# A change to a kernel

A Trainium2 kernel in raw Bass. Each change is traced through the code before it is run; then its result is given, and at the end why.

## The inputs

From the reference program:

~~~python
D_MODEL = 2048
BATCH = 1
SEQ = 256
DEPTH = 1
MIX_WIDTH = D_MODEL
MLA_WIDTH = D_MODEL // 2
HGRN_WIDTH = MIX_WIDTH - MLA_WIDTH
MLA_HEADS = 8
MLA_V_DIM = MLA_WIDTH // MLA_HEADS
MLA_NOPE_DIM = 128
MLA_ROPE_DIM = 64
MLA_Q_RANK = D_MODEL // 4
MLA_KV_RANK = D_MODEL // 8
ROPE_BASE = 10000.0
Q_BLOCK = 128
HGRN_HEADS = 8
HGRN_KEY_DIM = 128
HGRN_VAL_DIM = HGRN_WIDTH // HGRN_HEADS
HGRN_QK_WIDTH = HGRN_HEADS * HGRN_KEY_DIM
HGRN_CHUNK = 64
D_FF = 4 * D_MODEL
NORM_EPS = 1e-6
N_MOD = 6
IN_WIDTH = MLA_Q_RANK + MLA_KV_RANK + MLA_ROPE_DIM + 3 * HGRN_QK_WIDTH + 2 * HGRN_WIDTH
GRID_W = 64
WIN_R = 8
WIN_C = 16
ATTN_HEADS = 8
HEAD_DIM = 128
D_ATTN = ATTN_HEADS * HEAD_DIM
D_CONV = D_MODEL // 2
CONV_WIDTH = 31
CONV_PAD = CONV_WIDTH // 2
D_FF_2 = -(-8 * D_MODEL // (3 * 256)) * 256
EPS = 1e-6
IN_SPLITS = [D_ATTN, D_ATTN, D_ATTN, D_CONV, D_CONV, D_MODEL, D_MODEL]
N_IN = sum(IN_SPLITS)
_drawn_inputs = setup_inputs
def setup_inputs(seed=0):
    out = dict(first_inputs(seed))
    for name, value in second_inputs(seed + 1).items():
        if name != "x":
            out[name + "_2"] = value
    return out
def setup_inputs(seed=0):
    import zlib
    import numpy as np
    out = dict(_drawn_inputs(seed))
    spreads = {}
    factors = {'post_mix_g': 2.77,
     'pre_mlp_g': 2.831,
     'post_mlp_g': 2.819,
     'q_norm_g': 8.0,
     'kv_norm_g': 5.683,
     'hgrn_norm_g': 12.739,
     'hgrn_lb_logits_fwd': 3.093,
     'hgrn_lb_logits_bwd': 3.414,
     'rpb_2': 2.677,
     'conv_ln_b_2': 3.74,
     'b_dw_2': 2.782}
    for name, (base, spread) in spreads.items():
        noise = np.random.default_rng([zlib.crc32(name.encode()), seed]).standard_normal(out[name].shape)
        drawn = base * np.exp(spread * noise) if base else spread * noise
        out[name] = __import__('jax').numpy.asarray(drawn.astype(out[name].dtype))
    for name, factor in factors.items():
        out[name] = (out[name] * factor).astype(out[name].dtype)
    return out
~~~

## The kernel

This version passes the check below. Parts that the changes do not touch are left out, as marked.

~~~python
from contextlib import ExitStack
import numpy as np
import concourse.bass as bass
from concourse import mybir
F32 = mybir.dt.float32
F32R = mybir.dt.float32r
I32 = mybir.dt.int32
U8 = mybir.dt.uint8
ALU = mybir.AluOpType
ACT = mybir.ActivationFunctionType
AX = mybir.AxisListType
P = 128
T = 256
D = 2048
DT = D // P
# ... lines 16 to 21 stand in the diff
MOD_SLOTS = 4
EPS = 1e-6
Q_RANK, KV_RANK, ROPE = 512, 256, 64
D_FF, D_FF2 = 8192, 5632
# ... lines 26 to 47 left out
C_IDENT, C_FLIP, C_RT, C_WIN, C_FREQ, C_HEAD = 0, 128, 256, 320, 384, 385
C_COLS = 385 + 2 * HEADS
def constants():
# ... lines 51 to 53 left out
    half = ROPE // 2
# ... lines 55 to 66 left out
    for n, m in enumerate(LEVELS):
        blocks = np.arange(P).reshape(-1, 2, m)
        later, earlier = blocks[:, 1].ravel()[None], blocks[:, 0].ravel()[None]
# ... lines 70 to 83 stand in the diff
class Phase:
    def __init__(self, name, iters, body, side=None):
        self.name, self.iters, self.body, self.side = name, iters, body, side
        self.chunks = [(b, k0, kn) for b, (lin, _, _) in enumerate(body) for k0, kn in lin.chunks]
        self.n_chunks = len(self.chunks)
        self.n_panels = len(body)
        self.slot_uses = [sum(j % SLOTS == s for j in range(self.n_chunks)) for s in range(SLOTS)]
def plan_sides(phases):
    pieces = products = 0
    for ph in phases:
# ... lines 94 to 98 left out
def plan(phases, uses):
    chunks, uses, panels, extras = 0, list(uses), 0, 0
    last = [None] * SLOTS
    for ph in phases:
        ph.chunk0, ph.use0, ph.panel0, ph.extra0 = chunks, list(uses), panels, extras
        ph.last_before = list(last)
        for s in range(SLOTS):
            uses[s] += ph.slot_uses[s] * ph.iters
        ph.n_extra = sum(EXTRA[lin.kind] for lin, _, _ in ph.body)
# ... lines 108 to 114 left out
def build(nc, d, out):
    ctx = ExitStack()
    with ctx:
        at = [-(-nc.sbuf_base // 32) * 32]
        SBUF_END = nc.sbuf_usable_end
        def place(name, shape, dt, offset=None):
            size = int(np.prod(shape[1:])) * {F32: 4, F32R: 4, I32: 4, U8: 1}[dt]
            size = -(-size // 32) * 32
            if offset is None:
                offset = at[0]
                at[0] += size
            assert offset + size <= SBUF_END, (name, offset, size)
            return nc.alloc_sbuf_tensor_at(name, shape, dt, offset=offset)
        def sem(name):
            return ctx.enter_context(nc.semaphore(name))
# ... lines 130 to 138 stand in the diff
        masks = place("masks", [P, 2, len(LEVELS), P // 2], U8)
        ones = place("ones", [P, P], F32)
# ... lines 141 to 143 left out
        lb = place("lb", [P, 4, HEADS], F32)
        ring = place("ring", [P, 4, T], F32)
# ... lines 146 to 151 stand in the diff
        ident = consts[:, C_IDENT:C_IDENT + P]
        x_nat = place("x_nat", [P, 2, D], F32, big)
        v_rows = place("v_rows", [P, V_TILES, P], F32, big + 2 * D * 4)
        masks_i = place("masks_i", [P, 2 * len(LEVELS) * P // 2], I32, big + (2 * D + V_TILES * P) * 4)
        y_nat = place("y_nat", [P, 2, D], F32, big)
# ... lines 157 to 193 left out
        prob2_t = place("prob2_t", [P, 2, 2, T], F32, big + 18 * size_tile)
        z, zc = cb, ca
        mean = place("mean", [P, T], F32, big + 22 * size_tile)
        y2 = place("y2", [P, DT, T], F32, big + 16 * size_tile)
        tmp2 = place("tmp2", [P, 2, 2, T], F32, big + 72 * size_tile)
# ... lines 199 to 205 stand in the diff
        def lin(*a, **k):
            return Linear(*a, **k)
        in_h = lin(w_in, acts, col0=832, out=proj[:, 7:47, :])
        in_m = lin(w_in, acts, out=proj[:, 0:6, :])
        in_r = lin(w_in, acts, col0=704, width=P, tiles=(0,), out=proj[:, 6:7, :])
# ... lines 211 to 214 left out
        w_o = lin(d["w_out"][0], acts, out=y1)
        up = [lin(d["w_up"][0], acts, col0=h * D_FF // 2, out=ff1, kind="relu2", tmp=tmp1 if h else tmp_up)
              for h in range(2)]
        down = [lin(d["w_down"][0], ff1, row_tile=h * ff_half, row_tiles=ff_half, out=ym1,
                    kind="add" if h else "plain", tmp=tmp1) for h in range(2)]
        in_2 = lin(d["w_in_2"][0], acts, out=pr2)
        att_o = lin(d["w_attn_o_2"][0], heads_2, row_tiles=8, out=gate2[:, 0:16, :], kind="gated", tmp=tmp2)
        conv_o = lin(d["w_conv_o_2"][0], acts[:, 8:16], row_tiles=8, out=gate2[:, 0:16, :],
                     kind="gated_add", tmp=tmp2)
# ... lines 224 to 230 stand in the diff
                              (in_m, 0, 0), (in_m, 1, 0), (in_m, 2, 0), (in_r, 0, 0)]),
            Phase("uq", 2, [(uq, i, 4) for i in range(4)]),
            Phase("ukv", 2, [(ukv, i, 4) for i in range(4)]),
            Phase("w_o", panels // 2, [(w_o, 0, 2), (w_o, 1, 2)], Side(4, 4, 8)),
            Phase("up_0", 8, [(up[0], 0, 2), (up[0], 1, 2)], Side(2, 5, 4)),
# ... lines 236 to 238 left out
            Phase("in_c", 4, [(in_2, 12, 2), (in_2, 13, 2)]),
            Phase("in_qk", 4, [(in_2, 0, 2), (in_2, 1, 2)]),
            Phase("in_v", 1, [(in_2, 8 + i, 0) for i in range(4)]),
            Phase("in_g", 1, [(in_2, 20 + i, 0) for i in range(16)]),
            Phase("att_o", 1, [(att_o, i, 0) for i in range(panels)]),
# ... lines 244 to 250 stand in the diff
        landed = [sem(f"landed{s}") for s in range(SLOTS)]
        hi_ready = sem("hi_ready")
        lo_ready = sem("lo_ready")
        chunk_used = sem("chunk_used")
        half_ready = sem("half_ready")
        summed = sem("summed")
# ... lines 257 to 261 left out
        extra = sem("extra")
        sigmoid_ready = sem("sigmoid_ready")
        def chunk_seq(ph, it, j):
            return ph.chunk0 + it * ph.n_chunks + j
# ... lines 266 to 272 left out
        def panel_seq(ph, it, b):
            return ph.panel0 + it * ph.n_panels + b
# ... lines 275 to 284 left out
        def bank_pair(ph, b):
            return (ph.panel0 + b) % 2
        def summed_all(name):
            ph = by_name[name]
            return ph.panel0 + ph.n_panels * ph.iters
        def extra_all(name):
            ph = by_name[name]
            return ph.extra0 + ph.n_extra * ph.iters
        def column(name, i=0, n=1):
            return cols[:, COLUMN[name] + i:COLUMN[name] + i + n]
# ... lines 295 to 308 left out
        class Norm:
            def __init__(self, src, tiles, dim, bank=5):
                self.src, self.tiles, self.dim, self.bank = src, tiles, dim, bank
                self.squared = count("norm_squared", tiles)
                self.added = count("norm_added", tiles)
                self.stat = count("norm_stat", 3)
# ... lines 315 to 320 left out
        class Residual:
            def __init__(self, src):
                self.src = src
                self.scaled = count("residual_scaled", DT)
                self.added = count("residual_added", 4)
# ... lines 326 to 356 left out
        n_y1 = Norm(y1, DT, D)
# ... lines 358 to 360 left out
        n_m1 = Norm(ym1, DT, D)
        r_m1 = Residual(ym1)
        n_x3 = Norm(x_res, DT, D)
        a_x3 = Apply(x_res, DT, column("mix_pre_g_2", 0, DT), acts)
        att2 = Attention(v2, v2_tok, prob2, prob2_t, heads_2, NA_SCALE, bias, lag=2)
        s_conv = Split(zc, HEADS, acts[:, HEADS:2 * HEADS])
        s_merged = Split(gate2, DT, acts)
        n_y2 = Norm(y2, DT, D)
# ... lines 369 to 377 stand in the diff
            return summed, panel_seq(ph, it, b) + 1
        dve_chain = sem("dve_chain")
        loads = sem("loads")
        const_set, cols_turned, cols_moved, x_turned, x_moved = map(
# ... lines 382 to 384 left out
        c_sig, c_silu = map(sem, ("c_sig", "c_silu"))
        lb_diff, lb_sig, f_sig, f_done, k_done, ksum_done, q_done = map(
            sem, ("lb_diff", "lb_sig", "f_sig", "f_done", "k_done", "ksum_done", "q_done"))
        diag_mm, diag_moved = map(sem, ("diag_mm", "diag_moved"))
# ... lines 389 to 394 left out
        pos_landed, angles, sines, rot_mm, rot_done = map(
            sem, ("pos_landed", "angles", "sines", "rot_mm", "rot_done"))
        bias_landed, bias_mm, bias_done, cb_sig, z_done, conv_step = map(
            sem, ("bias_landed", "bias_mm", "bias_done", "cb_sig", "z_done", "conv_step"))
# ... lines 399 to 405 stand in the diff
        def _(sp):
            sp.dma_start(consts[:, :], d["consts"]).then_inc(loads, 16)
            for dst, src in vector_loads(d, v_rows, early=True):
                sp.dma_start(dst, src).then_inc(loads, 16)
            def mod_piece(section, pair, s):
                rows = bass.ds(pair * (2 * P) + (s // 2) * P, P)
                col = section * D + (s % 2) * MW
                sp.dma_start(w_mod_slots[:, s, :], w_mod[rows, col:col + MW]).then_inc(landed[s], 16)
            for section in range(2):
                for s in range(SLOTS):
                    if section:
                        sp.wait_ge(mod_products, SECTION_PIECES - SLOTS + s + 1)
                    mod_piece(section, 0, s)
                if section == 0:
                    for half in range(2):
                        sp.dma_start(x_nat[:, half, :], d["x"][0, half * P:(half + 1) * P, :]).then_inc(x_loads, 16)
                with sp.Fori(1, DT // 2) as pair:
                    for s in range(SLOTS):
                        sp.wait_ge(mod_products, pair * SLOTS + (section * SECTION_PIECES - SLOTS + s + 1))
                        mod_piece(section, pair, s)
            def chunk(ph, it, j, first):
                b, k0, kn = ph.chunks[j]
                lin_, p0, stride = ph.body[b]
                free = freed(ph, it, j, first)
                if free is not None:
                    sp.wait_ge(lo_ready, free)
                else:
                    sp.wait_ge(mod_products, 2 * SECTION_PIECES - SLOTS + j + 1)
                row = (lin_.row_tile + k0) * P
# ... lines 435 to 442 stand in the diff
                if not (first and n < MOD_SLOTS):
                    before = s.product0 + (it * s.pieces + (i + 1 - MOD_SLOTS)) * s.rows
                    if first and i < MOD_SLOTS:
                        before = s.product0
                    sp.wait_ge(side_products, before)
                col = s.section * D + i * s.width
                src = w_mod[bass.ds(it * (s.rows * P), s.rows * P), col:col + s.width]
                sp.dma_start(mod_w[:, i % MOD_SLOTS, :].rearrange("p (k n) -> p k n", k=s.rows),
                             src.rearrange("(k p) n -> p k n", p=P)).then_inc(mod_landed[i % MOD_SLOTS], 16)
            for ph in phases:
                if ph.name == "w_o":
                    sp.wait_ge(h_lo, 1)
# ... lines 455 to 458 left out
                if ph.iters > 1:
                    with sp.Fori(1, ph.iters) as it:
                        for j in range(ph.n_chunks):
                            chunk(ph, it, j, False)
# ... lines 463 to 472 stand in the diff
            pool.dma_start(masks_i[:, :], d["masks"]).then_inc(late_loads, 16)
            for dst, src in vector_loads(d, v_rows, early=False):
                pool.dma_start(dst, src).then_inc(late_loads, 16)
            pool.wait_ge(h_lo, 1)
            pool.dma_start(pos_i[ROPE:P, :],
                           d["positions"][0:1, :].to_broadcast([ROPE, T])).then_inc(pos_landed, 16)
            pool.wait_ge(*r_m1.added(4))
            for r in range(GRID_ROWS):
                for i in range(GRID_ROWS):
                    src = bass.AP(d["rpb_2"].tensor,
                                  (i - r + WIN_R - 1) * RPB_W + WIN_C - 1 - (GRID_W - 1),
# ... lines 484 to 489 stand in the diff
                lin_ = ph.body[b][0]
                seq, pair = panel_seq(ph, it, b), bank_pair(ph, b)
                if not (first and ph.panel0 + b < 2):
                    pe.wait_ge(summed, seq - 1)
                ids = chunk_ids(ph, b)
                for j in ids:
                    _, k0, kn = ph.chunks[j]
                    slot = j % SLOTS
                    pe.wait_ge(lo_ready, chunk_seq(ph, it, j) + 1)
                    if first and b == 0 and ph.name in ready:
                        pe.wait_ge(*ready[ph.name](k0 + kn))
                    for k in range(kn):
                        kk = k0 + k
                        at_first, at_last = j == ids[0] and k == 0, j == ids[-1] and k == kn - 1
                        for n, c in enumerate(lin_.tiles):
                            hi = w_hi[:, slot, k, c:c + P]
                            lo = w_lo[:, slot, k, c:c + P]
                            bank = 2 * pair + n
                            pe.matmul(ps[:, bank, :], hi, lin_.act[:, kk, :, :], start=at_first,
                                      stop=False, skip_group_check=True)
                            mm = pe.matmul(ps[:, bank, 0:T], lo, lin_.act[:, kk, 0, :], start=False,
                                           stop=at_last, skip_group_check=True)
                    mm.then_inc(chunk_used, 1)
                    beside(ph, j)
                if ph.name in out_norm and not first:
                    n = out_norm[ph.name]
                    for i in range(2):
                        done = (it * 2 + (b - 2)) * 2 + i
                        pe.wait_ge(*n.squared(done + 1))
# ... lines 519 to 524 stand in the diff
                "in_h": a_x1.lo, "up_0": a_x2.lo, "in_c": a_x3.lo, "gate_up": a_x4.lo,
                "w_o": lambda k: att1.lo(min(k, HEADS)), "att_o": att2.lo,
                "conv_o": lambda k: s_conv.lo(k // 2), "out_2": lambda k: s_merged.lo(k // 2),
                "down_0": relu_tiles("up_0"), "down_1": relu_tiles("up_1"),
                "down_2": lambda k: (extra, by_name["gate_up"].extra0 + 4 * (k // 2)),
            }
            def norm(n, first=0):
                for k in range(first, n.tiles):
                    pe.wait_ge(*n.squared(k + 1))
                    pe.matmul(ps[:, n.bank, 0:T], ones[:, :], ring[:, k % 4, :], start=k == 0,
                              stop=k == n.tiles - 1, skip_group_check=first > 0).then_inc(n.added.sem, 1)
            def turn_values(tiles, done):
                for i in range(2 * HEADS):
                    half, h = divmod(i, HEADS)
                    pe.transpose(ps[:, 4 + i // 4, (i % 4) * P:(i % 4 + 1) * P],
                                 tiles[:, h, half * P:(half + 1) * P], ident).then_inc(done.sem, 1)
            def attention_step(a, scores, u):
                def pv(h):
# ... lines 543 to 545 left out
                    for s in range(2):
                        mm = pe.matmul(ps[:, 7, 0:T], a.v_tok[:, s, h, :], a.prob_t[:, h % 2, s, :],
# ... lines 548 to 554 left out
                if 0 <= v < UNITS:
# ... lines 556 to 558 left out
                    for s in range(2):
                        mm = pe.transpose(ps[:, 6, s * P:(s + 1) * P],
                                          a.prob[:, v % 2, s * P:(s + 1) * P], ident)
                    mm.then_inc(a.turned.sem, 1)
# ... lines 563 to 572 left out
            def beside(ph, j):
                if ph.name == "in_m" and j % 2 == 1 and j < 2 * N_STEPS - 1:
                    level_step((j + 1) // 2)
                if ph.name == "in_v" and j % 2 == 1 and j < 13:
# ... lines 577 to 582 stand in the diff
                        pe.matmul(ps[:, 5, 0:T], ones[:, :], ring[:, k % 4, :], start=k == 0,
                                  stop=k == HEADS - 1).then_inc(ln_mm, 1)
# ... lines 585 to 589 left out
            def sum_mods(acc, groups, first=0):
                for g in range(first, first + groups):
                    for i in range(8):
                        mm = pe.matmul(ps[:, 4, 8 * g + i:8 * g + i + 1], acc[:, g, i * P:(i + 1) * P],
                                       ones[:, 0:1], start=True, stop=True)
                    mm.then_inc(mod_mm, 1)
            def start():
# ... lines 597 to 599 left out
                for g in range(8):
                    half, b4 = divmod(g, 4)
                    if g >= 4:
                        pe.wait_ge(x_moved, g - 3)
                    for i in range(4):
                        mm = pe.transpose(ps[:, b4, i * P:(i + 1) * P],
# ... lines 606 to 616 left out
            def hgrn_start():
# ... lines 618 to 620 left out
                for h in range(HEADS):
                    for half in range(2):
                        i = 2 * h + half
                        cut = slice(half * P, (half + 1) * P)
# ... lines 625 to 727 left out
            def before_att_o():
                pe.wait_ge(conv_step, TAPS * HEADS)
                pe.wait_ge(*att2.lo(HEADS))
                for k in range(HEADS):
                    mm = pe.matmul(ps[:, 4, 0:T], ones[:, :], zc[:, k, :], start=k == 0, stop=k == HEADS - 1)
                mm.then_inc(ln_mm, 1)
            def before_gate_up():
                pe.wait_ge(summed, summed_all("out_2"))
                norm(n_y2, DT - 4)
                norm(n_x4)
            hooks = {
# ... lines 739 to 741 left out
                "gate_up": before_gate_up,
            }
            start()
# ... lines 745 to 751 stand in the diff
                    for b in range(len(ph.body)):
                        panel(ph, 1, b, False, opens=True)
                if ph.iters > 1:
# ... lines 755 to 771 stand in the diff
                lin_ = ph.body[b][0]
                for j in ids:
                    kn, slot = ph.chunks[j][2], j % SLOTS
                    uses = ph.use0[slot] + it * ph.slot_uses[slot] + j // SLOTS + 1
                    act.wait_ge(landed[slot], uses * 16)
# ... lines 777 to 790 stand in the diff
                    tile = (before[0] * 2 + before[1]) * 2
                    act.wait_ge(*panel_written(ph, *before))
                    act.wait_ge(*n.added(tile - 2))
                    for i in range(2):
                        act.activation(ring[:, 2 * (1 - b) + i, :], n.src[:, bass.ds(tile + i, 1), :],
                                       ACT.Square).then_inc(n.squared.sem, 1)
                pair, n = bank_pair(ph, b), len(lin_.tiles)
                if not (first and ph.panel0 + b < 2):
                    act.wait_ge(summed, seq - 1)
                act.copy(half_sum[:, pair, 0:n, :], ps[:, 2 * pair:2 * pair + n, T:2 * T]).then_inc(half_ready, 1)
                if lin_.kind == "gate":
                    act.wait_ge(summed, seq + 1)
# ... lines 803 to 808 stand in the diff
            def squares(n, residual=None, first=0):
                for k in range(first, n.tiles):
                    if residual and k % 4 == 0:
                        act.wait_ge(*residual.added(k // 4 + 1))
                    if k >= 4:
                        act.wait_ge(*n.added(k - 3))
                    act.activation(ring[:, k % 4, :], n.src[:, k, :], ACT.Square).then_inc(n.squared.sem, 1)
            def norm(n, residual=None, first=0):
                squares(n, residual, first)
                root(rstd[:, :], n.stat)
            def apply(a):
                for k in range(a.tiles):
                    act.wait_ge(*a.scaled(k + 1))
                    if a.shift is None:
                        act.copy(a.dst[:, k, 0, :], ring[:, k % 4, :]).then_inc(a.hi.sem, 1)
# ... lines 824 to 835 left out
            def attention_step(a, u):
                if u < UNITS:
# ... lines 838 to 840 left out
                    src = ps[:, 4 + u % 2, 0:T] if a.bias is None else a.prob[:, u % 2, :]
                    act.activation(a.prob[:, u % 2, :], src, ACT.Exp, bias=small[:, u, 1:2],
                                   scale=a.scale if a.bias is None else 1.0,
                                   accum_out=small[:, u, 2:3]).then_inc(a.exped.sem, 1)
                if 2 <= u < UNITS + 2:
                    v = u - 2
                    h, half = divmod(v, 2)
# ... lines 848 to 852 left out
                if u >= 4 and u % 2 == 0 and (u - 4) // 2 < HEADS:
                    h = (u - 4) // 2
                    act.wait_ge(*a.out(h + 1))
                    act.copy(a.dst[:, h, 0, :], ps[:, 7, 0:T]).then_inc(a.hi.sem, 1)
# ... lines 857 to 862 stand in the diff
                            act.wait_ge(ln_center, k + 1)
                            if k >= 4:
                                act.wait_ge(ln_mm, 1 + k - 3)
                            act.activation(ring[:, k % 4, :], zc[:, k, :], ACT.Square).then_inc(ln_sq, 1)
                    if j == 6:
                        act.activation(gate2[:, DT:, :], gate2[:, DT:, :], ACT.Sigmoid).then_inc(gates_sig, 1)
                    if j == 8:
                        root(rstd[:, :], ln_stat)
                    if j == 13:
                        act.wait_ge(ln_bias, HEADS)
                        act.activation(cb, zc, ACT.Sigmoid).then_inc(ln_sig, 1)
# ... lines 874 to 879 left out
            def start():
# ... lines 881 to 883 left out
                for g in range(8):
                    half, b4 = divmod(g, 4)
# ... lines 886 to 964 left out
            def before_out_2():
                act.wait_ge(extra, extra_all("conv_o"))
                split_tiles(s_merged)
            def before_gate_up():
                act.wait_ge(summed, summed_all("out_2"))
                norm(n_y2, first=DT - 2)
                norm(n_x4, r_y2)
                apply(a_x4)
            hooks = {"in_h": before_in_h, "in_m": before_in_m, "uq": before_uq, "ukv": before_ukv, "w_o": before_w_o,
                     "up_0": before_up_0, "in_c": before_in_c,
                     "in_qk": gate_z, "in_g": before_in_g, "att_o": before_att_o,
# ... lines 976 to 987 stand in the diff
            def link(ins):
                ins.then_inc(dve_chain, 1)
                count[0] += 1
                dve.wait_ge(dve_chain, count[0])
            def split(ph, it, b, first, ids):
                lin_ = ph.body[b][0]
                for j in ids:
# ... lines 995 to 1001 stand in the diff
            def beside(ph, it, j, first):
                for i in pieces_at(ph, j):
                    modulation(ph, it, i, first)
                if ph.name == "in_m" and j % 2 == 1 and 3 <= j < 2 * N_STEPS + 3:
                    level_step((j - 3) // 2)
                if ph.name == "in_v" and j % 2 == 1:
                    bias_step((j - 1) // 2)
                if ph.name == "in_g" and j % 3 == 2 and (j - 2) // 3 < ATT_STEPS:
                    attention_step(att2, (j - 2) // 3)
                if ph.name == "att_o":
                    layer_norm_step(j)
                if ph.name in ("in_qk", "in_v", "in_g"):
                    round_ = ("in_qk", "in_v", "in_g").index(ph.name)
                    taps, before = ROUND_TAPS[round_], sum(ROUND_TAPS[:round_])
                    tiles = HEADS // ph.iters
                    steps = tiles * taps
                    for n in range(j * steps // ph.n_chunks, (j + 1) * steps // ph.n_chunks):
                        i, tap = divmod(n, taps)
                        convolution(it * tiles + i, before + tap, it * steps + (HEADS * before + n))
            def modulation(ph, it, i, first):
                s = ph.side
                slot = i % MOD_SLOTS
# ... lines 1024 to 1036 left out
            def convolution(tile, n, done):
                tap = (PAD, *range(PAD), *range(PAD + 1, TAPS))[n]
                shift = tap - PAD
                to, end = max(0, -shift), min(T, T - shift)
# ... lines 1041 to 1050 left out
            def evict(ph, it, b, first):
                lin_, p0, stride = ph.body[b]
                seq = panel_seq(ph, it, b)
                pair, n = bank_pair(ph, b), len(lin_.tiles)
# ... lines 1055 to 1060 stand in the diff
                    dve.tensor_tensor(lin_.out[:, tiles, :], high, low, ALU.add).then_inc(summed, 1)
                    return
                tmp = lin_.tmp[:, pair, :, :]
                dve.tensor_tensor(tmp, high, low, ALU.add).then_inc(summed, 1)
                dve.wait_ge(summed, seq + 1)
                if lin_.kind == "add":
                    o = lin_.out[:, tiles, :]
                    dve.tensor_tensor(o, o, tmp, ALU.add).then_inc(extra, 1)
                elif lin_.kind == "gated":
                    o = lin_.out[:, tiles, :]
                    dve.tensor_tensor(o, o, tmp, ALU.mult).then_inc(extra, 1)
                elif lin_.kind == "gated_add":
                    dve.tensor_tensor(tmp, tmp, gate2[:, bass.ds(tile0 + DT, n), :], ALU.mult).then_inc(extra, 1)
                    dve.wait_ge(extra, ex + 1)
                    o = lin_.out[:, tiles, :]
                    dve.tensor_tensor(o, o, tmp, ALU.add).then_inc(extra, 1)
                elif lin_.kind == "gate":
                    dve.wait_ge(sigmoid_ready, it + 1)
                    dve.tensor_tensor(gate3[:, :, :], gate3[:, :, :], tmp, ALU.mult).then_inc(extra, 1)
                else:
                    if lin_.kind == "relu2":
                        dve.scalar_tensor_tensor(tmp, tmp, 0.0, tmp, ALU.max, ALU.mult).then_inc(extra, 1)
                    else:
                        dve.wait_ge(extra, ex)
                        dve.tensor_tensor(tmp, gate3[:, :, :], tmp, ALU.mult).then_inc(extra, 1)
                    dve.wait_ge(extra, ex + 1)
                    hi = lin_.out[:, tiles, 0, :]
# ... lines 1088 to 1093 stand in the diff
                dve.wait_ge(*stat(3))
            def norm(n):
                dve.wait_ge(*n.added(n.tiles))
                dve.tensor_scalar(rstd[:, :], ps[:, n.bank, 0:T], 1.0 / n.dim, EPS, ALU.mult,
                                  ALU.add).then_inc(n.stat.sem, 1)
                invert_root(rstd[:, :], n.stat)
            def apply(a):
                def low(k):
                    dve.wait_ge(*a.hi(k + 1))
                    hi = a.dst[:, k, 0, :].bitcast(F32)
# ... lines 1104 to 1119 left out
            def residual(r, gain):
                for j in range(4):
                    for k in range(4 * j, 4 * j + 4):
                        dve.scalar_tensor_tensor(r.src[:, k, :], r.src[:, k, :], gain[:, k:k + 1],
                                                 rstd[:, :], ALU.mult, ALU.mult).then_inc(r.scaled.sem, 1)
                    dve.wait_ge(*r.scaled(4 * j + 4))
                    cut = slice(4 * j, 4 * j + 4)
                    dve.tensor_tensor(x_res[:, cut, :], x_res[:, cut, :], r.src[:, cut, :],
                                      ALU.add).then_inc(r.added.sem, 1)
                dve.wait_ge(*r.added(4))
# ... lines 1130 to 1398 left out
            def before_out_2():
                dve.wait_ge(extra, extra_all("conv_o"))
                split_tiles(s_merged)
            def before_gate_up():
                dve.wait_ge(summed, summed_all("out_2"))
# ... lines 1404 to 1407 left out
            hooks = {"in_h": before_in_h, "in_m": before_in_m, "uq": before_uq, "ukv": rope_angles, "w_o": before_w_o,
                     "up_0": before_up_0,
                     "down_0": lambda: take_mods(2, 10), "in_c": before_in_c, "in_qk": gate_z,
                     "att_o": before_att_o, "conv_o": before_conv_o, "out_2": before_out_2,
# ... lines 1412 to 1420 stand in the diff
            ids = chunk_ids(ph, b)
            split(ph, it, b, first, ids[:SLOTS])
# ... lines 1423 to 1432 left out
    before = None
    for ph in phases:
# ... lines 1435 to 1439 left out
        before = (ph, ph.iters - 1, last, ph.iters == 1)
    evict(*before)
def chunk_ids(ph, b):
    return [j for j, (bb, _, _) in enumerate(ph.chunks) if bb == b]
def vector_loads(d, v_rows, early):
    for name, rows in VECTORS:
        src = d[name].rearrange("a (r p) -> (a r) p", p=P) if name != "w_dw_2" else \
# ... lines 1447 to 1474 left out
~~~

## The check

Each version is built for the chip and then run in the instruction-level simulator with its race detector on. The run must end, and the outputs must be finite and agree with the reference within bounds. A version can fail by a data race, a semaphore race, a deadlock, NaN or inf, wrong values, a read of memory that it has not written, or a refusal by the build. The simulator fills memory that was never written with NaN and refuses most reads of bytes that still belong to an earlier tile.

## Change 1, to the kernel above

~~~diff
--- before.py
+++ after.py
@@ -16,6 +16,8 @@
 HEADS = 8
 KT = 4
 CW = 256
+NK = 2
+NW = 512
 SLOTS = 4
 MW = 1024
 SECTION_PIECES = 2 * DT
@@ -70,14 +72,16 @@
         masks[:, 0, n] = s // m == later // m - 1
         masks[:, 1, n] = s // m == earlier // m + 1
     return c, masks.reshape(P, -1)
-EXTRA = {"plain": 0, "relu2": 3, "add": 1, "gated": 1, "gated_add": 2, "gate": 1, "up": 3}
+EXTRA = {"plain": 0, "relu2": 3, "add": 1, "gated": 1, "gated_add": 2, "gate": 1, "up": 3, "tokens": 0}
 class Linear:
     def __init__(self, w, act, row_tile=0, row_tiles=DT, col0=0, width=CW, tiles=(0, P), out=None,
                  kind="plain", step=CW, tmp=None):
         self.w, self.act, self.row_tile, self.row_tiles = w, act, row_tile, row_tiles
         self.col0, self.width, self.tiles, self.out, self.kind = col0, width, tiles, out, kind
         self.step, self.tmp = step, tmp
-        self.chunks = [(k, min(KT, row_tiles - k)) for k in range(0, row_tiles, KT)]
+        self.by_token = kind == "tokens"
+        depth = NK if self.by_token else KT
+        self.chunks = [(k, min(depth, row_tiles - k)) for k in range(0, row_tiles, depth)]
 class Side:
     def __init__(self, rows, section, pieces):
         self.rows, self.section, self.pieces, self.width = rows, section, pieces, MW // rows
@@ -130,9 +134,12 @@
         w_raw = place("w_raw", [P, SLOTS, KT, CW], F32)
         w_hi = place("w_hi", [P, SLOTS, KT, CW], F32R)
         w_lo = place("w_lo", [P, SLOTS, KT, CW], F32R)
+        wide = [t[:].rearrange("p s k n -> p s (k n)").rearrange("p s (k n) -> p s k n", n=NW)
+                for t in (w_raw, w_hi, w_lo)]
         x_res = place("x_res", [P, DT, T], F32)
         acts_at = at[0]
         acts = place("acts", [P, DT, 2, T], F32R)
+        half_sum_at = at[0]
         half_sum = place("half_sum", [P, 2, 2, T], F32)
         cols = place("cols", [P, V_TILES * P], F32)
         consts = place("consts", [P, C_COLS], F32)
@@ -146,6 +153,8 @@
         rstd = place("rstd", [P, T], F32)
         rstd_h = rstd[0:HEADS, :]
         small = place("small", [P, 16, 4], F32)
+        ss = place("ss", [P, 2, D // NW], F32)
+        stat = place("stat", [P, 2], F32)
         big = at[0]
         size_tile = T * 4
         ps = ctx.enter_context(nc.psum_tensor("ps", [P, 8, 512], F32))
@@ -199,7 +208,10 @@
         ff2 = place("ff2", [P, D_FF2 // P, 2, T], F32R, big)
         tmp3 = place("tmp3", [P, 2, 2, T], F32, big + 2 * (D_FF2 // P) * size_tile)
         gate3 = place("gate3", [P, 2, T], F32, big + (2 * (D_FF2 // P) + 4) * size_tile)
-        ym2 = place("ym2", [P, DT, T], F32, acts_at)
+        y_tok = place("y_tok", [P, 2, D], F32, acts_at)
+        x_tok = place("x_tok", [P, 2, D], F32, acts_at + 2 * D * 4)
+        g_row = place("g_row", [P, D], F32, big + 2 * (D_FF2 // P) * size_tile)
+        square = place("square", [P, NW], F32, half_sum_at)
         w_mod, w_in = d["w_mod"][0], d["w_in"][0]
         ug = D_FF2
         panels = D // CW
@@ -224,7 +236,7 @@
         out_2 = lin(d["w_out_2"][0], acts, out=y2)
         gate_l = lin(d["w_gate_up_2"][0], acts, out=None, kind="gate", tmp=tmp3)
         up_l = lin(d["w_gate_up_2"][0], acts, col0=ug, out=ff2, kind="up", tmp=tmp3)
-        down2 = lin(d["w_down_2"][0], ff2, row_tiles=D_FF2 // P, out=ym2)
+        down2 = lin(d["w_down_2"][0], ff2, row_tiles=D_FF2 // P, width=NW, step=NW, out=y_tok, kind="tokens")
         phases = plan([
             Phase("in_h", 8, [(in_h, 0, 2), (in_h, 1, 2)], Side(2, 2, 8)),
             Phase("in_m", 1, [(in_h, 16, 0), (in_h, 17, 0), (in_h, 18, 0), (in_h, 19, 0),
@@ -244,7 +256,7 @@
             Phase("conv_o", panels // 2, [(conv_o, 0, 2), (conv_o, 1, 2)]),
             Phase("out_2", panels // 2, [(out_2, 0, 2), (out_2, 1, 2)]),
             Phase("gate_up", D_FF2 // CW, [(gate_l, 0, 1), (up_l, 0, 1)]),
-            Phase("down_2", panels // 2, [(down2, 0, 2), (down2, 1, 2)]),
+            Phase("down_2", 1, [(down2, i, 0) for i in range(D // NW)]),
         ], uses=[DT] * SLOTS)
         plan_sides(phases)
         by_name = {ph.name: ph for ph in phases}
@@ -369,9 +381,7 @@
         r_y2 = Residual(y2)
         n_x4 = Norm(x_res, DT, D)
         a_x4 = Apply(x_res, DT, column("ffn_pre_g_2", 0, DT), acts)
-        n_m2 = Norm(ym2, DT, D)
-        r_m2 = Residual(ym2)
-        out_norm = {"w_o": n_y1, "down_1": n_m1, "out_2": n_y2, "down_2": n_m2}
+        out_norm = {"w_o": n_y1, "down_1": n_m1, "out_2": n_y2}
         def panel_written(ph, it, b):
             if ph.body[b][0].kind == "add":
                 return extra, extra_seq(ph, it, b) + 1
@@ -399,7 +409,10 @@
         ln_mm, ln_mean, ln_center, ln_sq, ln_norm, ln_bias, ln_sig, gates_sig = map(
             sem, ("ln_mm", "ln_mean", "ln_center", "ln_sq", "ln_norm", "ln_bias", "ln_sig",
                   "gates_sig"))
-        out_turned, out_moved, out_stored = map(sem, ("out_turned", "out_moved", "out_stored"))
+        x_tok_turned, x_tok_moved, g_row_landed, panel_squared = map(
+            sem, ("x_tok_turned", "x_tok_moved", "g_row_landed", "panel_squared"))
+        sq_sum, sq_root, sq_inv, out_ready, out_stored = map(
+            sem, ("sq_sum", "sq_root", "sq_inv", "out_ready", "out_stored"))
         bias_rows = bias[:].rearrange("p s h i c -> p (s h i c)").rearrange("p (n w) -> p n w", w=512)
         block = ctx.enter_context(nc.Block())
         @block.sync
@@ -435,8 +448,8 @@
                 panel = p0 + it * stride
                 src = lin_.w[row:row + kn * P, bass.ds(panel * lin_.step + lin_.col0, lin_.width)]
                 slot = j % SLOTS
-                sp.dma_start(w_raw[:, slot, 0:kn, 0:lin_.width],
-                             src.rearrange("(k p) n -> p k n", p=P)).then_inc(landed[slot], 16)
+                to = wide[0][:, slot, 0:kn, :] if lin_.by_token else w_raw[:, slot, 0:kn, 0:lin_.width]
+                sp.dma_start(to, src.rearrange("(k p) n -> p k n", p=P)).then_inc(landed[slot], 16)
             def side(ph, it, i, first):
                 s = ph.side
                 n = piece_seq(ph, it, i)
@@ -463,10 +476,10 @@
                             for i in pieces_at(ph, j):
                                 side(ph, it, i, False)
             for g in range(8):
-                quarter, half = divmod(g, 2)
-                cut = slice(quarter * 512, (quarter + 1) * 512)
-                sp.wait_ge(out_moved, g + 1)
-                sp.dma_start(out[0, half * P:(half + 1) * P, cut], y_nat[:, half, cut]).then_inc(out_stored, 16)
+                half, quarter = divmod(g, 4)
+                cut = slice(quarter * NW, (quarter + 1) * NW)
+                sp.wait_ge(out_ready, g + 1)
+                sp.dma_start(out[0, half * P:(half + 1) * P, cut], y_tok[:, half, cut]).then_inc(out_stored, 16)
             sp.wait_ge(out_stored, 8 * 16)
         @block.gpsimd
         def _(pool):
@@ -484,6 +497,8 @@
                                   [[1, GRID_W], [RPB_H * RPB_W, HEADS], [1, GRID_W]])
                     rows = slice((r % 2) * GRID_W, (r % 2 + 1) * GRID_W)
                     pool.dma_start(bias[rows, r // 2, :, i, :], src).then_inc(bias_landed, 16)
+            pool.wait_ge(extra, extra_all("gate_up"))
+            pool.dma_start(g_row[:, :], d["ffn_post_g_2"][0:1, :].to_broadcast([P, D])).then_inc(g_row_landed, 16)
         @block.tensor
         def _(pe):
             def panel(ph, it, b, first, opens=False):
@@ -519,6 +534,38 @@
                         pe.matmul(ps[:, 5, 0:T], ones[:, :], ring[:, 2 * b + i, :], stop=False,
                                   start=opens and b == i == 0,
                                   skip_group_check=True).then_inc(n.added.sem, 1)
+            def token_panel(ph, b):
+                lin_ = ph.body[b][0]
+                seq, pair = panel_seq(ph, 0, b), bank_pair(ph, b)
+                pe.wait_ge(summed, seq - 1)
+                if b >= 2:
+                    pe.wait_ge(panel_squared, 2 * (b - 1))
+                ids = chunk_ids(ph, b)
+                for j in ids:
+                    _, k0, kn = ph.chunks[j]
+                    slot = j % SLOTS
+                    pe.wait_ge(lo_ready, chunk_seq(ph, 0, j) + 1)
+                    if b == 0 and ph.name in ready:
+                        pe.wait_ge(*ready[ph.name](k0 + kn))
+                    for k in range(kn):
+                        at_first, at_last = j == ids[0] and k == 0, j == ids[-1] and k == kn - 1
+                        hi, lo = wide[1][:, slot, k, :], wide[2][:, slot, k, :]
+                        for half in range(2):
+                            o = ps[:, 2 * pair + half, :]
+                            a_hi, a_lo = (lin_.act[:, k0 + k, i, half * P:(half + 1) * P] for i in range(2))
+                            pe.matmul(o, a_hi, hi, start=at_first, stop=False)
+                            pe.matmul(o, a_hi, lo, start=False, stop=False)
+                            mm = pe.matmul(o, a_lo, hi, start=False, stop=at_last)
+                    mm.then_inc(chunk_used, 1)
+                    beside(ph, j)
+            def turn_residual(g):
+                half, quarter = divmod(g, 4)
+                if g >= 4:
+                    pe.wait_ge(x_tok_moved, g - 3)
+                for i in range(4):
+                    mm = pe.transpose(ps[:, 4 + g % 4, i * P:(i + 1) * P],
+                                      x_res[:, 4 * quarter + i, half * P:(half + 1) * P], ident)
+                mm.then_inc(x_tok_turned, 1)
             def relu_tiles(name):
                 return lambda k: (extra, by_name[name].extra0 + 3 * (k // 2))
             ready = {
@@ -577,6 +624,8 @@
                     bias_step((j + 3) // 2)
                 if ph.name == "in_g" and j % 3 == 2 and (j + 1) // 3 < ATT_STEPS:
                     attention_step(att2, scores_2, (j + 1) // 3)
+                if ph.name == "down_2" and j >= 24 and j % 2 == 0 and (j - 24) // 2 < 8:
+                    turn_residual((j - 24) // 2)
                 if ph.name == "att_o" and 1 <= j <= 4:
                     for k in (2 * j - 2, 2 * j - 1):
                         pe.wait_ge(ln_sq, k + 1)
@@ -745,7 +794,10 @@
             for ph in phases:
                 hooks.get(ph.name, lambda: None)()
                 for b in range(len(ph.body)):
-                    panel(ph, 0, b, True)
+                    if ph.body[b][0].by_token:
+                        token_panel(ph, b)
+                    else:
+                        panel(ph, 0, b, True)
                 looped = 1
                 if ph.name in out_norm:
                     looped = 2
@@ -755,17 +807,6 @@
                     with pe.Fori(looped, ph.iters) as it:
                         for b in range(len(ph.body)):
                             panel(ph, it, b, False)
-            pe.wait_ge(summed, summed_all("down_2"))
-            norm(n_m2, DT - 4)
-            for g in range(8):
-                quarter, half = divmod(g, 2)
-                pe.wait_ge(*r_m2.added(quarter + 1))
-                if g >= 4:
-                    pe.wait_ge(out_moved, g - 3)
-                for i in range(4):
-                    mm = pe.transpose(ps[:, g % 4, i * P:(i + 1) * P],
-                                      x_res[:, 4 * quarter + i, half * P:(half + 1) * P], ident)
-                mm.then_inc(out_turned, 1)
         @block.scalar
         def _(act):
             def split(ph, it, b, first, ids):
@@ -777,14 +818,20 @@
                     free = freed(ph, it, j, first)
                     if free is not None:
                         act.wait_ge(chunk_used, free)
-                    act.copy(w_hi[:, slot, 0:kn, 0:lin_.width],
-                             w_raw[:, slot, 0:kn, 0:lin_.width]).then_inc(hi_ready, 1)
+                    if lin_.by_token:
+                        act.copy(wide[1][:, slot, 0:kn, :], wide[0][:, slot, 0:kn, :]).then_inc(hi_ready, 1)
+                    else:
+                        act.copy(w_hi[:, slot, 0:kn, 0:lin_.width],
+                                 w_raw[:, slot, 0:kn, 0:lin_.width]).then_inc(hi_ready, 1)
                     if not (first and b == 0):
                         beside(ph, it, j, first)
             def evict(ph, it, b, first):
                 lin_ = ph.body[b][0]
                 seq = panel_seq(ph, it, b)
                 act.wait_ge(chunk_used, chunk_seq(ph, it, chunk_ids(ph, b)[-1]) + 1)
+                if lin_.by_token:
+                    squares_by_token(ph, b)
+                    return
                 if ph.name in out_norm and not (first and b == 0):
                     n = out_norm[ph.name]
                     before = (it, b - 1) if b else (it - 1, 1)
@@ -803,6 +850,12 @@
                     if not first:
                         act.wait_ge(extra, extra_seq(ph, it, b))
                     act.activation(gate3[:, :, :], lin_.tmp[:, pair, :, :], ACT.Sigmoid).then_inc(sigmoid_ready, 1)
+            def squares_by_token(ph, b):
+                for half in range(2):
+                    if b or half:
+                        act.wait_ge(panel_squared, 2 * b + half)
+                    act.activation(square[:, :], ps[:, 2 * bank_pair(ph, b) + half, :], ACT.Square,
+                                   accum_out=ss[:, half, b:b + 1]).then_inc(panel_squared, 1)
             def root(ap, stat):
                 act.wait_ge(*stat(1))
                 act.activation(ap, ap, ACT.Sqrt).then_inc(stat.sem, 1)
@@ -857,6 +910,12 @@
             def beside(ph, it, j, first):
                 if ph.name == "in_g" and j % 3 == 2 and (j - 2) // 3 < ATT_STEPS:
                     attention_step(att2, (j - 2) // 3)
+                if ph.name == "down_2" and j >= 28 and j % 2 == 0 and (j - 28) // 2 < 8:
+                    g = (j - 28) // 2
+                    half, quarter = divmod(g, 4)
+                    act.wait_ge(x_tok_turned, g + 1)
+                    act.copy(x_tok[:, half, quarter * NW:(quarter + 1) * NW],
+                             ps[:, 4 + g % 4, :]).then_inc(x_tok_moved, 1)
                 if ph.name == "att_o":
                     if 2 <= j <= 5:
                         for k in (2 * j - 4, 2 * j - 3):
@@ -976,12 +1035,8 @@
                      "conv_o": before_conv_o, "out_2": before_out_2, "gate_up": before_gate_up}
             start()
             follow_stream(act, phases, split, evict, hooks, beside)
-            act.wait_ge(summed, summed_all("down_2"))
-            norm(n_m2, first=DT - 2)
-            for g in range(8):
-                quarter, half = divmod(g, 2)
-                act.wait_ge(out_turned, g + 1)
-                act.copy(y_nat[:, half, quarter * 512:(quarter + 1) * 512], ps[:, g % 4, :]).then_inc(out_moved, 1)
+            act.wait_ge(sq_sum, 2)
+            act.activation(stat[:, :], stat[:, :], ACT.Sqrt).then_inc(sq_root, 1)
         @block.vector
         def _(dve):
             count = [0]
@@ -995,7 +1050,8 @@
                     kn, slot = ph.chunks[j][2], j % SLOTS
                     dve.wait_ge(hi_ready, chunk_seq(ph, it, j) + 1)
                     cut = (slice(None), slot, slice(0, kn), slice(0, lin_.width))
-                    dve.tensor_tensor(w_lo[cut], w_raw[cut], w_hi[cut].bitcast(F32),
+                    raw, high, low = wide if lin_.by_token else (w_raw, w_hi, w_lo)
+                    dve.tensor_tensor(low[cut], raw[cut], high[cut].bitcast(F32),
                                       ALU.subtract).then_inc(lo_ready, 1)
                     if not (first and b == 0):
                         beside(ph, it, j, first)
@@ -1055,6 +1111,9 @@
                 tile0 = 2 * (p0 + it * stride)
                 tiles = bass.ds(tile0, n)
                 ex = extra_seq(ph, it, b)
+                if lin_.by_token:
+                    weigh_by_gain(ph, b)
+                    return
                 high, low = ps[:, 2 * pair:2 * pair + n, 0:T], half_sum[:, pair, 0:n, :]
                 dve.wait_ge(half_ready, seq + 1)
                 if lin_.kind == "plain":
@@ -1088,6 +1147,13 @@
                     dve.tensor_scalar(hi, tmp, 1.0, None, ALU.mult).then_inc(extra, 1)
                     dve.wait_ge(extra, ex + 2)
                     dve.tensor_tensor(lin_.out[:, tiles, 1, :], tmp, hi.bitcast(F32), ALU.subtract).then_inc(extra, 1)
+            def weigh_by_gain(ph, b):
+                dve.wait_ge(chunk_used, chunk_seq(ph, 0, chunk_ids(ph, b)[-1]) + 1)
+                dve.wait_ge(g_row_landed, 16)
+                cut, bank = slice(b * NW, (b + 1) * NW), 2 * bank_pair(ph, b)
+                dve.tensor_tensor(y_tok[:, :, cut], ps[:, bank:bank + 2, :],
+                                  g_row[:, cut].rearrange("p (o n) -> p o n", o=1).to_broadcast([P, 2, NW]),
+                                  ALU.mult).then_inc(summed, 1)
             def invert_root(ap, stat):
                 dve.wait_ge(*stat(2))
                 dve.reciprocal(ap, ap).then_inc(stat.sem, 1)
@@ -1412,9 +1478,21 @@
                      "gate_up": before_gate_up}
             start()
             follow_stream(dve, phases, split, evict, hooks, beside)
+            dve.wait_ge(panel_squared, 2 * len(by_name["down_2"].body))
+            dve.tensor_reduce(stat[:, :], ss[:, :, :], AX.X, ALU.add).then_inc(sq_sum, 1)
+            dve.wait_ge(sq_sum, 1)
+            dve.tensor_scalar(stat[:, :], stat[:, :], 1.0 / D, EPS, ALU.mult, ALU.add).then_inc(sq_sum, 1)
+            dve.wait_ge(sq_root, 1)
+            dve.reciprocal(stat[:, :], stat[:, :]).then_inc(sq_inv, 1)
+            dve.wait_ge(sq_inv, 1)
             dve.wait_ge(summed, summed_all("down_2"))
-            norm(n_m2)
-            residual(r_m2, column("ffn_post_g_2", 0, DT))
+            dve.wait_ge(x_tok_moved, 8)
+            for g in range(8):
+                half, quarter = divmod(g, 4)
+                cut = slice(quarter * NW, (quarter + 1) * NW)
+                y = y_tok[:, half, cut]
+                dve.scalar_tensor_tensor(y, y, stat[:, half:half + 1], x_tok[:, half, cut],
+                                         ALU.mult, ALU.add).then_inc(out_ready, 1)
 def follow_stream(eng, phases, split, evict, hooks, beside):
     def run(ph, it, first, before):
         for b in range(len(ph.body)):
~~~

### Trace

1. Hunks in order.
   - Constants: `NK=2`, `NW=512`; kind `"tokens"` with EXTRA 0; `Linear.chunks` has depth 2 for it.
   - `wide`: views of `w_raw`, `w_hi`, `w_lo` as [P, 4, 2, 512].
   - New buffers `ss`, `stat`; overlays `y_tok`, `x_tok` on `acts`, `g_row` on `tmp3`/`gate3`, `square` on `half_sum`.
   - `down2` becomes 4 panels of 512 columns with one iteration; `n_m2`, `r_m2` and their `out_norm` entry go.
   - Semaphores: `x_tok_turned`, `x_tok_moved`, `g_row_landed`, `panel_squared`, `sq_sum`, `sq_root`, `sq_inv`, `out_ready` are new; `out_turned`, `out_moved` go.
   - SP: wide loads, and stores from `y_tok`. Pool: the `g_row` DMA.
   - PE: `token_panel` on banks 0-3, `turn_residual` on banks 4-7; the final norm and transposes go.
   - ACT: wide copies, `squares_by_token`, `x_tok` moves, final root.
   - DVE: wide subtraction, `weigh_by_gain`, final reduction, inversion and residual.

2. Shapes and chunk counts. `down2` has 5632/128 = 44 row tiles, hence 22 chunks of 2 per panel and 88 in all. A slot is 4·256 = 1024 words, and 2·512 = 1024, so the view fits. The load takes 256 rows and columns `panel*512`, panel 0 to 3, covering 2048. DVE's `cut` is `(slice(None), slot, slice(0, kn), slice(0, lin_.width))`, where width 512 matches the view. The plan sees 22 uses per slot. The body of `freed` is left out; it keys on sequence numbers, which stay consistent in the printed `plan`.

3. The matmul. `pe.matmul(o, a_hi, hi, ...)` has stationary [128, 128 tokens] and moving [128, 512], both F32R; the output is 512 fp32 words, one bank. Per half the products are hi·hi, hi·lo and lo·hi, with `start=at_first` once per bank and `stop=at_last` on the final product. The two halves use separate banks, 2·pair and 2·pair+1, so neither start clears the other's written-bits. The PSUM page of the Trainium skill puts the zero region at one bank times the written quadrants. Transposes during panel 1 go to banks 4-7 and disturb neither group.

4. Could PE overwrite a bank before both readers finish? Panel b waits `summed, seq - 1`, covering DVE's evict of panel b-2. For b=2 it also waits `panel_squared` 2, both squares of panel 0; for b=3 it waits 4, panel 1. Panels 0 and 1 follow gate_up panels, whose `summed` lies behind `half_ready`. Closed.

5. Overlays on `acts`. `acts` is 16·2·256·4 = 32768 bytes; `y_tok` takes 16384 and `x_tok` the next 16384. Last readers are the gate_up matmuls. DVE's first `y_tok` write follows `chunk_used` of down_2 chunk 21; ACT's first `x_tok` write follows `x_tok_turned`, raised by PE after chunk 24. PE matmuls complete in program order, so both writes come later.

6. `square` covers 2048 of `half_sum`'s 4096 bytes. Could DVE still be reading `half_sum`? PE in panel 0 waits `ready["down_2"]`: k0+kn runs 2 to 44, so extra runs `extra0+4` to `extra0+88`, the whole of gate_up (22 iterations × 4). Those increments follow DVE's `half_sum` reads through `summed`. ACT squares only after panel 0's last `chunk_used`. Ordered.

7. `g_row` is 8192 bytes at big+88 KiB: `tmp3` 4096, `gate3` 2048 and 2048 beyond. Pool waits `extra_all("gate_up")`, reached only when the last operation has read `tmp3`; `gate3` was read earlier, and ACT's sigmoid is behind `sigmoid_ready`. What earlier phases kept in the last 2048 bytes is left out, but such accesses precede gate_up. DVE waits `g_row_landed, 16`. The new end is 2 KiB past `gate3`, plus 64 bytes for `ss` and `stat`; the full SBUF total cannot be formed from printed lines.

8. Slots and deadlock around the residual transposes. PE turns g at j=24+2g, that is 24 to 38; ACT moves g at j=28+2g, that is 28 to 42. First trip: ACT splits chunk 28 after chunk 24 was used, then waits `x_tok_turned` 1, which PE raises right after chunk 24. PE at j=32 (g=4, bank 4) waits `x_tok_moved` 1, from ACT at j=28; that wait needs no later PE work. Last: PE j=38 waits 4, from ACT j=34; ACT j=42 waits 8, from PE j=38. No cycle. `split` skips `beside` only for first and b==0, chunks 0 to 21.

9. Evict placement. `split(ph, it, b, first, ids[:SLOTS])` precedes the previous panel's evict. For panel 1, chunks 22-25 are split, then panel 0 is squared and weighed after `chunk_used` of chunk 21. PE's panel 1 does not itself wait for panel 0's evict; panel 2 does, and it is issued long before. The `g_row` DMA depends only on gate_up. No cycle.

10. Do ACT and DVE meet in a bank? ACT reads `ps[:, 2 * bank_pair(ph, b) + half, :]` and DVE reads `ps[:, bank:bank + 2, :]`; both wait the panel's `chunk_used`. Nothing orders them, and their times likely overlap. Both are reads, so no byte has a conflicting write. The PSUM page nevertheless says two engines on one bank and quadrant collide on hardware, reads against reads included. This stays open: the check is a simulator with a race detector, and no printed line shows whether read pairs are counted.

11. Operand legality. `weigh_by_gain` has one PSUM input, one broadcast SBUF input and an SBUF output, all [P, 2, 512]. `Square` reads one bank into `square` and accumulates into `ss[:, half, b:b+1]`; each `square` rewrite is ordered by `panel_squared` 2b+half. The pool DMA is fp32 to fp32, broadcast on the source only. The positional order accepted by `tensor_reduce` is not shown.

12. Tail. All eight `ss` words are written before `panel_squared` 8. DVE reduces the inner axis to [P, 2], then scales by 1/D plus EPS at `sq_sum` 1 to 2; ACT takes the root, and DVE inverts and waits `sq_inv`. The final loop waits `summed_all("down_2")` and `x_tok_moved` 8. Half and quarter match those in `turn_residual` and the SP stores, which wait `out_ready` g+1. The result is y·g·rstd + x, with squares taken before the gain, as a norm needs. The old tail used `column("ffn_post_g_2")` with the same formula; whether left-out code alters that column is not printed.

13. Removed waits. `out_moved` and `out_turned` went together on PE, ACT and SP. `n_m2` and `r_m2` vanish from all three engines. `x_res` is no longer updated at the end; PE reads its value after `r_y2`, which precedes `a_x4`, whose low parts PE awaited for gate_up.

14. Weighing. Every write-bearing overlap is ordered, and counts, shapes and arithmetic agree. The riskiest new access is the paired ACT and DVE read of step 10. Byte-wise it is not a race, and its reuse by PE is closed by `pe.wait_ge(panel_squared, 2 * (b - 1))` with the `summed` wait. If bank conflicts between reads are counted, it would be met first, as a data race. The forecast is a pass, with that reservation.

Verdict before the run: it passes the check (chance of passing: 64 in 100).

### Result

The version failed with a data race.

~~~text
PsumBankConflict: PSUM bank conflict (core 0): DVE READ(ps) and the earlier Activation READ(ps) both use PSUM bank 0, partitions 0-31, and nothing orders them: the earlier instruction is Activation instruction #1385 and engine DVE is only synchronized with Activation instructions through #1384.
Prior Instruction I-14138 : ACT Activation wait:S[chunk_used]>=806 out=[dt.float32@square_112_set:[[512, 128], [1, 512]], dt.float32@ss_66_set:[[8, 128], [1, 1]]] in=[dt.float32@ps_set:[[4096, 128], [1, 512]], 0, 1, 0] func=ActivationFunctionType.Square  update:S[panel_squared]++1
Current Instruction I-18465 : DVE TensorTensor wait:S[g_row_landed]>=16 out=[dt.float32@y_tok_109_set:[[4096, 128], [2048, 2], [1, 512]]] in=[dt.float32@ps_set:[[4096, 128], [1, 1024]], dt.float32@g_row_111_set:[[2048, 128], [0, 2], [1, 512]]] op=AluOpType.mult  update:S[summed]++1
~~~

## Trying a fix

Step 10 of the trace found it: ACT's `Square` (#1385, waiting `chunk_used` 806) and DVE's `tensor_tensor` after `g_row_landed` 16 both read bank 0, unordered. DVE must await both squares of its panel, count 2b+2, before reading the pair.

~~~diff
--- before.py
+++ after.py
@@ -1150,4 +1150,5 @@
             def weigh_by_gain(ph, b):
                 dve.wait_ge(chunk_used, chunk_seq(ph, 0, chunk_ids(ph, b)[-1]) + 1)
+                dve.wait_ge(panel_squared, 2 * b + 2)
                 dve.wait_ge(g_row_landed, 16)
                 cut, bank = slice(b * NW, (b + 1) * NW), 2 * bank_pair(ph, b)
~~~

Counts 2, 4, 6 and 8 cover both halves of panels 0 to 3, so every DVE read of a bank pair follows ACT's reads. The squares await only `chunk_used` and earlier squares, never this panel's `summed`, so no cycle is seen. PE's reuse of the pair stays guarded by both counts. What remains is a fault hidden behind the first: an ordering in the rest of the stream, the tail's values, or an overlay resting on left-out lines. Chance of passing: 87 in 100.

The patched version passed the check.

The run confirms that the added wait satisfies the check and that the check finds no second fault behind the first; the patched version was not run on a chip. The patch cures the fault, since one DVE instruction reads both banks and so needs both squares done. It gives up the overlap of DVE's read with ACT's squares of the same panel. With it, `summed` already implies the `panel_squared` count that PE awaits.

## Why change 1 failed

The PSUM page of the Trainium skill decides the case: two engines on one bank and quadrant must be ordered, reads included. In the passing kernel `half_ready` ordered ACT's copy out of the pair before DVE's read, and the by-token return in DVE's `evict` skips that wait.

A run on a chip would be harmed if the reads overlap: the page measured ScalarE-read against VectorE-read raising PSUM_COLLISION, with colliding readers mostly getting wrong data.

The trace in hindsight. Step 10 found the pair and the missing order, then left it open as depending on whether "read pairs are counted". Step 14 discounted it: "Byte-wise it is not a race". The check as printed lists a data race and does not mention bank conflicts, so whether it counts read pairs was indeed not printed. But the page cited in step 10 includes reads against reads, and a pair which that page forbids, with no wait between the engines, should have been forecast as a fault. The contrast with `dve.wait_ge(half_ready, seq + 1)` was also printed; step 4 even relied on `half_ready` for the gate_up panels without noting that the by-token path drops that order.

Step 9 holds: panel 0's evicts come right after chunk 25's split, long before panel 2, which waits for them. Step 13 has PE awaiting low parts of `a_x4`; the table passes `a_x4.lo`, so that holds.

To carry over. When a change adds PSUM accesses or drops a handshake that ordered them, list which banks and quadrants PE, ACT and DVE each access. For every one that two engines share, find waits, direct or through other engines, that keep their accesses apart, even if both only read.
